# A change to a kernel

A Trainium2 kernel in raw Bass. Each change is traced through the code before it is run; then its result is given, and at the end why.

## The inputs

From the reference program:

~~~python
D_MODEL = 2048
BATCH = 1
SEQ = 256
DEPTH = 1
DEC_BATCH = 8
DEC_SEQ = 4
PAST_LEN = 256
PAGE_SIZE = 128
GDN_HEADS = 8
GDN_DK = 128
GDN_DV = 128
GDN_CONV = 4
GDN_CHUNK = 64
GDN_QK_W = GDN_HEADS * GDN_DK
GDN_V_W = GDN_HEADS * GDN_DV
DSA_HEADS = 8
DSA_KV_HEADS = 2
DSA_HEAD_DIM = 128
IDX_HEADS = 8
IDX_DIM = 64
IDX_SCALE = IDX_HEADS ** -0.5 * IDX_DIM ** -0.5
DSA_TOPK = 256
Q_BLOCK = 128
ROPE_THETA = 500000.0
ROPE_FRACTION = 4
D_FF = 5632
FFN_CONV = 3
NORM_EPS = 1e-6
kernel_name = "hybrid_gdn_dsa_convffn_decode_step"
~~~

The reference program's inputs, by name, type and shape:

~~~text
x_prompt: float32 [1, 256, 2048]
x_sample: float32 [8, 4, 2048]
c_prompt: float32 [1, 2048]
c_sample: float32 [8, 2048]
cache_k: float32 [1, 20, 128, 2, 128]
cache_v: float32 [1, 20, 128, 2, 128]
cache_idx_k: float32 [1, 20, 128, 64]
page_table: int32 [8, 2]
state_gdn: float32 [1, 8, 8, 128, 128]
state_gdn_conv: float32 [1, 8, 3, 3072]
state_ffn_conv: float32 [1, 8, 2, 11264]
w_ada: float32 [1, 2048, 12288]
b_ada: float32 [1, 12288]
g_norm1: float32 [1, 2048]
w_in: float32 [1, 2048, 10328]
w_gdn_conv: float32 [1, 4, 3072]
a_log: float32 [1, 8]
dt_bias: float32 [1, 8]
g_gdn_norm: float32 [1, 128]
w_gdn_out: float32 [1, 1024, 2048]
w_dsa_out: float32 [1, 1024, 2048]
w_o: float32 [1, 2048, 2048]
g_norm2: float32 [1, 2048]
w_up: float32 [1, 2048, 11264]
w_ffn_conv: float32 [1, 3, 11264]
b_ffn_conv: float32 [1, 11264]
w_down: float32 [1, 5632, 2048]
g_final: float32 [2048]
~~~

## The kernel

This version passes the check below. Parts that the changes do not touch are left out, as marked.

~~~python
from contextlib import ExitStack
import numpy as np
import concourse.bass as bass
from concourse import mybir
P = 128
D_MODEL, SEQ, DB, TS = 2048, 256, 8, 4
PAGE, PAST, NPOOL = 128, 256, 20
H, DK, CONV = 8, 128, 4
QH, KV, HD = 8, 2, 128
IH, ID = 8, 64
D_FF, FCONV = 5632, 3
ROPE_THETA, EPS = 500000.0, 1e-6
# ... lines 13 to 26 left out
LV = 7
# ... lines 28 to 137 left out
def constants():
# ... lines 139 to 144 left out
    c["lev"] = np.stack([((i >> (l + 1)) == (j >> (l + 1))) & (((i >> l) & 1) == 1) & (((j >> l) & 1) == 0)
                         for l in range(LV)], 1).astype(f)
# ... lines 147 to 189 left out
CONST_SIZE = {"ident": P, "ones": P, "folds": TB * NCP, "eps": 1, "one": 1, "neg": P, "lev": LV * P, "neg_s": P, "lev_s": 2 * P, "pnm": NS, "maskb": DB * NS,
# ... lines 191 to 194 left out
def decoder_step(nc, A, O):
# ... lines 196 to 199 left out
    with ctx:
# ... lines 201 to 220 left out
        lev = cv["lev"].rearrange("p (l i) -> p l i", l=LV)
# ... lines 222 to 301 left out
        kt_c = jp.take("kt_c", [P, DB, KV, L_S])
        p_tm = jp.take("p_tm", [P, 2, DB, P])
        sc_p = jp.take("sc_p", [P, P + SEQ])
        wk_p = Place(jp.at - 4 * (P + SEQ) - 4 * 2 * DB * P).take("wk_p", [P, P + SEQ])
        assert jp.at <= z_at
        zp = Place(z_at)
        sm_a = zp.take("sm_a", [H, N])
        sm_b = zp.take("sm_b", [H, N])
        sm_t = zp.take("sm_t", [H, 2, N])
        rel = zp.take("rel", [P, 4, SEQ])
        assert zp.at <= dsa_at
        tp = Place(tail_at)
        v_c = tp.take("v_c", [P, DB, PAST // PAGE, KV * HD])
        iqm = tp.take("iqm", [P, 2, DB // 2, IH // 2, NS])
        np_ = Place(rows_at)
        sq = np_.take("sq", [P, 2, N])
        ht_at = np_.at
        hs = Place(ht_at).take("hs", [P, KT, NS])
        np_.at += 4 * HB * N
        hf = np_.take("hf", [P, HB, SEQ])
        amul = np_.take("amul", [P, KT, NC])
        c_f = np_.take("c_f", [P, KT, NCP])
        gp = Place(ring_at + 2 * 4 * KS * CT * P)
        bt = gp.take("bt", [P, 2, 4, P])
        tt = gp.take("tt", [P, 8, P])
        dec = Place(gp.at).take("dec", [P, 4, P])
        x_p = gp.take("x_p", [P, 4, P])
        kend = gp.take("kend", [P, 4, P])
        nv = gp.take("nv", [P, 4, P])
        assert gp.at <= rest_at
        sq_ = Place(rest_at)
        sqp = sq_.take("sqp", [P, 2 * H, SEQ])
        sqs = sq_.take("sqs", [P, 2 * H, NS])
        assert sq_.at <= qkv_at
        gq = Place(tail_at)
        st = gq.take("st", [P, 2, DB, P])
        rows_q = Place(gq.at).take("rows_q", [H, 4, H, NS])
        kmask = gq.take("kmask", [P, DB, P])
        qkd = gq.take("qkd", [P, 4, P])
        o_t = gq.take("o_t", [P, 4, P])
        u_t = gq.take("u_t", [P, 2, P])
        st_p = gq.take("st_p", [P, 2, P])
        st_fin = gq.take("st_fin", [P, 2, P])
        r_1 = gq.take("r_1", [P, 2, P])
        gs = Place(dead_at)
        kqv = gs.take("kqv", [P, 3, P])
        e_s = Place(gs.at).take("e_s", [P, P])
        x_s = gs.take("x_s", [P, P])
        qkd_s = gs.take("qkd_s", [P, P])
        bt_s = gs.take("bt_s", [P, 2, P])
        tt_s = gs.take("tt_s", [P, 2, P])
        nv_s = gs.take("nv_s", [P, P])
        ks_c = gs.take("ks_c", [P, 2, P])
        r_s = gs.take("r_s", [P, P])
        u_s = gs.take("u_s", [P, P])
        o_s = gs.take("o_s", [P, P])
        junk = gs.take("junk", [P, P])
        assert gs.at <= dead_end, (gs.at, dead_end)
        NT = 2 * H + 2
        sm = Place(small_at)
        tb = sm.take("tb", [P, 8, NT])
        ln_t = sm.take("ln_t", [P, 2, NT])
        ik_t = sm.take("ik_t", [P, NT])
        fb = sm.take("fb", [P, 2, DB])
        eend = sm.take("eend", [P, H * DB + 2 * H])
        em = sm.take("em", [H, 2, H])
        ssq = sm.take("ssq", [P, 4])
        rsq = sm.take("rsq", [P, 4])
        ssq_s = sm.take("ssq_s", [P, 1])
# ... lines 371 to 376 stand in the diff
        rows_m = rows[:, 1:3, 0:SEQ]
        mix = Place(qkv_at + 2 * H * N * 4).take("mix_hi", [P, KT, N], f32r)
        fa = Place(qkv_at)
        act_hi = fa.take("act_hi", [P, 4 * FC, N], f32r)
        act_lo = fa.take("act_lo", [P, 4 * FC, N], f32r)
        assert fa.at <= dsa_at
        fp = Place(dsa_at)
        y_g = fp.take("y_g", [P, CT, N])
        y_v = fp.take("y_v", [P, CT, N])
        ftl = fp.take("ftl", [P, 2 * FT, HI_F])
        fpt = fp.take("fpt", [P, 2 * FT, FCONV - 1])
        assert fp.at <= rows_at
        fh = Place(np_.at)
        hcx = fh.take("hcx", [P, 2 * FT, NS])
        htmp = Place(ht_at).take("htmp", [P, 2 * FT, DB])
        for q_ in (pl, gq, tp, fh):
            assert q_.at <= nc.sbuf_usable_end, (q_.at, nc.sbuf_usable_end)
        bank = [ctx.enter_context(nc.psum_tensor(f"bank{i}", [P, 512], f32)) for i in range(8)]
        def sem(name):
            return ctx.enter_context(nc.semaphore(name))
        raw_in = [sem(f"raw_in{i}") for i in range(RAW)]
        raw_free = [sem(f"raw_free{i}") for i in range(RAW)]
        hi_ready = sem("hi_ready")
        lo_ready, lo_dve = sem("lo_ready"), sem("lo_dve")
        ring_free = sem("ring_free")
        cond_cp = sem("cond_cp")
        cond_done = sem("cond_done")
        grp_free = [sem(f"grp_free{i}") for i in range(4)]
        c_in = sem("c_in")
        const_in, x_in, out_done = sem("const_in"), sem("x_in"), sem("out_done")
        x_back = [sem("x_back0"), sem("x_back1")]
        c_ready = sem("c_ready")
        sq_ready, sq_used, ssq_ready, rs_ready = sem("sq_ready"), sem("sq_used"), sem("ssq_ready"), sem("rs_ready")
        xr_ready, sq_sum = sem("xr_ready"), sem("sq_sum")
        x_in2 = sem("x_in2")
        h_t, h_hi_ready, h_lo_ready = sem("h_t"), sem("h_hi_ready"), sem("h_lo_ready")
        hs_t, hs_hi, hs_lo = sem("hs_t"), sem("hs_hi"), sem("hs_lo")
        conv_w, conv_y, conv_used, conv_z = sem("conv_w"), sem("conv_y"), sem("conv_used"), sem("conv_z")
        small_done = sem("small_done")
        row_dve, row_act = sem("row_dve"), sem("row_act")
        G = {n: sem("gdn_" + n) for n in (
            "pe rq tr sq ssq ln rowm e dec kend nv t bt xs us s1c r1 o rs on ot og oh ol spout").split()}
        Q = {n: sem("quad_" + n) for n in "pe kqv e dec nv t bt xs ksc r us o rs on up og oh ol".split()}
        sin, sout = [sem("quad_sin0"), sem("quad_sin1")], [sem("quad_sout0"), sem("quad_sout1")]
        g_steps = ["bc", "kt", "vt"] + [f"{n}{l}" for l in range(LV) for n in ("x", "dt")] + ["u0", "s1", "ks", "u1", "s2"]
        g_pe = lambda u, what: len(g_steps) * u + g_steps.index(what) + 1
        q_steps = ["kt", "vt", "x0", "dt0", "x1", "dt1", "kss", "", "", "", "kt2", "u", "oc", "ss"] + 7 * [""] + ["ot"]
        q_pe = lambda s, what, n=0: len(q_steps) * s + q_steps.index(what) + 1 + n
        ada_free, pd_done, mix_part, mix_cast = sem("ada_free"), sem("pd_done"), sem("mix_part"), sem("mix_cast")
        X = {n: sem("dsa_" + n) for n in (
            "load raw rot rotd v l8 iwt iwd sw idx rel acc iqm sidx srel ssc newk ikl kvl vt vtd clr qm "
            "s m p pn pt ptm pts o on ot end outd").split()}
        g_sig, mix_done = sem("g_sig"), sem("mix_done")
        x_done = sem("x_done")
        tap_done, tap_used, y_done, sil_done = sem("tap_done"), sem("tap_used"), sem("y_done"), sem("sil_done")
        act_done, act_hi_done, act_ready, down_done = sem("act_done"), sem("act_hi_done"), sem("act_ready"), sem("down_done")
        hist_in, hist_z = sem("hist_in"), sem("hist_z")
        y_ready = sem("y_ready")
        used = [0] * 4
        gbase = {}
        for name, groups, sets in (("ada1", KT // CT, 2), ("in", N_IN, 2), ("go", KT // CT, 4), ("wo", KT // CT, 3),
                                   ("up0", 16, 2), ("dn0", 8, 2), ("up1", 16, 2), ("dn1", 8, 2), ("up2", 12, 2), ("dn2", 8, 2)):
            gbase[name] = list(used)
            for s_ in range(sets):
                used[s_] += (groups - s_ + sets - 1) // sets
        def grp(name, sets, g, i=0, per=0):
            return g % sets, gbase[name][g % sets] + g // sets + i * (per // sets)
        stretches, uses = [], [0] * RAW
        for first, end, size in ((0, BASE["in"], RAW), (BASE["in"], BASE["ada2"], RAW_I), (BASE["mix"], BASE["go"], RAW_M), (BASE["go"], NSLOTS, RAW)):
# ... lines 446 to 592 left out
        def _(act):
# ... lines 594 to 681 left out
            def first_norms():
# ... lines 683 to 685 left out
                A_(tb[:, T_N, :], ln_t[:, 0, :], ACT.Exp, scale=0.5)
                A_(ik_t[:, :], ln_t[:, 0, :], ACT.Exp, scale=-1.0)
                A_(tb[:, T_C, :], ln_t[:, 1, :], ACT.Exp, scale=-0.5).then_inc(G["ln"], 1)
# ... lines 689 to 839 left out
            def pair_norm(u):
                act.wait_ge(G["o"], u + 1)
                unused = [r_1[:, 0, :], r_1[:, 1, :], st_p[:, 0, :], st_p[:, 1, :]]
                for ch in range(4):
                    A_(unused[ch], o_t[:, ch, :], ACT.Square, scale=t_p(T_C, u, ch), accum_out=ssq[:, ch:ch + 1])
# ... lines 845 to 853 left out
            def pair_act(u, k):
# ... lines 855 to 857 left out
                if k in range(2, 2 + 2 * LV, 2):
                    l = (k - 2) // 2
                    act.wait_ge(G["pe"], g_pe(u, f"x{l}"))
                    if l == 0:
                        act.wait_ge(G["bt"], LV * u + 2)
                    A_(x_p[:, :, :].rearrange("p c n -> p (c n)"), bank[3][:, :], ACT.Copy).then_inc(G["xs"], 1)
# ... lines 864 to 873 left out
            def quad_act(s, k):
# ... lines 875 to 880 left out
                if k in (2, 4):
                    act.wait_ge(Q["pe"], q_pe(s, f"x{k // 2 - 1}"))
                    A_(x_s[:, :], bank[7][:, 2 * P:3 * P], ACT.Copy).then_inc(Q["xs"], 1)
# ... lines 884 to 1031 left out
        def _(dve):
            V = nc.vector
            T_, S_, STT, CP = V.tensor_tensor, V.tensor_scalar, V.scalar_tensor_tensor, V.tensor_copy
# ... lines 1035 to 1044 left out
            def cond_bias(m):
# ... lines 1046 to 1048 left out
                T_(halves(ada), bank[2 * (m % 2) + 1][:, 0:CT * 2 * NCP].rearrange("p (c q n) -> p q c n", c=CT, q=2)[:, :, :, 0:NC],
                   vec[:, V_BADA:V_BADA + 2 * KT].rearrange("p (q k) -> p q k", q=2)[:, :, k:k + CT].unsqueeze(3).to_broadcast([P, 2, CT, NC]),
                   ALU.add).then_inc(grp_free[m % 2], 1)
                dve.drain()
                STT(amul[:, k:k + CT, :], ada[:, KT + k:KT + k + CT, :], 1.0, vec[:, V_G1 + k:V_G1 + k + CT].unsqueeze(2).to_broadcast([P, CT, NC]),
                    ALU.add, ALU.mult).then_inc(h_t, 1)
            def add_squares(q):
                t = 4 * q
                dve.wait_ge(sq_ready, q + 1)
                T_(sq1[:, t:t + 2, :], sq1[:, t:t + 2, :], sq1[:, t + 2:t + 4, :], ALU.add)
                dve.drain()
                T_(sq1[:, t, :], sq1[:, t, :], sq1[:, t + 1, :], ALU.add).then_inc(sq_sum, 1)
# ... lines 1061 to 1070 left out
            def samples(b):
# ... lines 1072 to 1075 left out
                T_(tb4(hs[:, k, :]), tb4(hs[:, k, :]), of_b(ada[:, k, 1:NC]), ALU.add).then_inc(hs_t, 1)
# ... lines 1077 to 1112 left out
            def scale_shift(n, sub):
                gcol = V_G1 if n == 0 else V_G2
                g_b = vec[:, gcol:gcol + KT].unsqueeze(2).to_broadcast([P, KT, NC])
                STT(amul[:, :, :], ada[:, (3 * sub + 1) * KT:(3 * sub + 2) * KT, :], 1.0, g_b, ALU.add, ALU.mult)
# ... lines 1117 to 1124 left out
                T_(tb_(hs[:, :, :]), tb_(hs[:, :, :]), of_b(ada[:, 3 * sub * KT:(3 * sub + 1) * KT, 1:NC]), ALU.add).then_inc(hs_t, 1)
                for k in range(KT):
                    dve.wait_ge(h_lo_ready, n * KT + k + 1)
                    STT(hf[:, k % HB, :], x[:, k, 0:SEQ], amul[:, k, 0:1], bank[7][:, 0:SEQ], ALU.mult, ALU.mult).then_inc(h_t, 1)
# ... lines 1129 to 1145 left out
            def sin_part(n):
# ... lines 1147 to 1152 left out
                for t_, c in tiles:
                    T_(t_, t_, bank[4 + c][:, 0:N], ALU.add)
                dve.drain()
                dve.sem_inc(X["rotd"], 1)
            def rows_part():
                dve.wait_ge(row_act, 1)
                STT(sm_t[:, 1, :], sm_t[:, 0, :], 0.0, sm_a[:, :], ALU.max, ALU.add)
                S_(sm_b[:, :], sm_b[:, :], 1.0, None, ALU.add)
                dve.drain()
                V.memset(sm_t[:, 0, :], 1.0)
                S_(sm_t[:, 1, :], sm_t[:, 1, :], heads_v[:, 0:1], -1.0, ALU.mult, ALU.mult)
                V.reciprocal(rows[:, 1, :], sm_b[:, :])
                dve.drain()
                for c in range(2):
                    V.tensor_tensor_scan(rows[:, 0, c * P:(c + 1) * P], sm_t[:, 0, 0:P], sm_t[:, 1, c * P:(c + 1) * P], 0.0,
                                         ALU.mult, ALU.add)
                CP(rows[:, 0, SEQ:SEQ + DB], sm_t[:, 1, SEQ:SEQ + DB])
                for t in range(1, TS):
                    dve.drain()
                    o_ = SEQ + t * DB
                    T_(rows[:, 0, o_:o_ + DB], rows[:, 0, o_ - DB:o_], sm_t[:, 1, o_:o_ + DB], ALU.add)
                dve.drain()
                for c in range(2):
                    S_(rows[:, 3, c * P:(c + 1) * P], rows[:, 0, c * P:(c + 1) * P], rows[:, 0, (c + 1) * P - 1:(c + 1) * P], None, ALU.subtract)
                T_(rows[:, 3, SEQ:].rearrange("p (t b) -> p t b", b=DB), rows[:, 0, SEQ:].rearrange("p (t b) -> p t b", b=DB),
                   rows[:, 0, N - DB:N].unsqueeze(1).to_broadcast([H, TS, DB]), ALU.subtract).then_inc(row_dve, 1)
            def accumulate(m):
# ... lines 1180 to 1183 left out
                if h_ == 0:
                    S_(out_, in_, w_, None, ALU.mult)
                else:
                    STT(out_, in_, w_, out_, ALU.mult, ALU.add)
# ... lines 1188 to 1214 left out
            def prompt_bias():
                T_(wk_p[:, :], wk_p[:, :], sc_p[:, :], ALU.not_equal)
                dve.drain()
                S_(sc_p[:, 0:P], causal[:, 0, 0:P], 0.0, None, ALU.is_gt)
                S_(sc_p[:, P:], causal[:, 1, :], 0.0, None, ALU.is_gt)
# ... lines 1220 to 1222 left out
                S_(bias_p[:, :], wk_p[:, :], BIG, -BIG, ALU.mult, ALU.add)
                dve.drain()
            def sample_bias():
# ... lines 1226 to 1234 left out
                S_(s_, causal_s, 0.0, None, ALU.is_gt)
# ... lines 1236 to 1238 left out
                S_(bias_s[:, :], w_, BIG, -BIG, ALU.mult, ALU.add)
# ... lines 1240 to 1246 left out
            def scores_part(u):
                dve.wait_ge(X["s"], u + 1)
                if u < KV:
                    T_(s_s[:, :], bank[4][:, 0:L_S], bias_s[:, :], ALU.add)
# ... lines 1251 to 1253 left out
                    S_(stat[:, 0, 2:3], stat[:, 2, 2:3], -(HD ** -0.5), None, ALU.mult)
# ... lines 1255 to 1262 left out
                T_(s_p[:, :], bank[4][:, 0:P + SEQ], bias_p[:, :], ALU.add)
# ... lines 1264 to 1267 left out
                S_(stat[:, 0, 0:2], stat[:, 2, 0:2], -(HD ** -0.5), None, ALU.mult)
# ... lines 1269 to 1279 left out
            def out_part(u):
                dve.wait_ge(X["o"], u + 1)
                if u < KV:
                    V.reciprocal(stat[:, 3, 2:3], stat[:, 1, 2:3])
                    dve.drain()
                    S_(o_n[:, 0, :], bank[6][:, 0:P], stat[:, 3, 2:3], None, ALU.mult)
                else:
                    V.reciprocal(stat[:, 3, 0:2], stat[:, 1, 0:2])
                    dve.drain()
                    for c in range(2):
                        S_(o_n[:, c, :], bank[6][:, c * P:(c + 1) * P], stat[:, 3, c:c + 1], None, ALU.mult)
# ... lines 1291 to 1303 left out
                    CP(do_r[:, h, 0:SEQ], bank[7][:, 0:SEQ])
                    dve.drain()
                    T_(do_r[:, LO_TILE[h], 0:SEQ], bank[7][:, 0:SEQ], do_r[:, h, 0:SEQ].bitcast(f32), ALU.subtract)
                dve.drain()
                dve.sem_inc(X["end"], 1)
            def history():
                dve.wait_ge(const_in, 80)
                h0, h1, h2 = (ccx[:, :, m * DB:(m + 1) * DB] for m in range(CONV - 1))
                wq = lambda w_: vec[:, V_WC + w_ * QKV_T:V_WC + (w_ + 1) * QKV_T].unsqueeze(2).to_broadcast([P, QKV_T, DB])
                T_(h0, h0, wq(0), ALU.mult)
                T_(ctmp[:, :, :], h1, wq(1), ALU.mult)
                dve.drain()
                T_(h0, h0, ctmp[:, :, :], ALU.add)
                T_(h1, h1, wq(0), ALU.mult)
                dve.drain()
                T_(ctmp[:, :, :], h2, wq(2), ALU.mult)
                dve.drain()
                T_(h0, h0, ctmp[:, :, :], ALU.add)
                dve.drain()
                T_(ctmp[:, :, :], h2, wq(1), ALU.mult)
                T_(h2, h2, wq(0), ALU.mult)
                dve.drain()
                T_(h1, h1, ctmp[:, :, :], ALU.add)
                dve.drain()
            def conv_taps(n):
                bs, _ = grp("in", 2, n)
                g = n - N_QKV
                t, y = 2 * g, cy[:, g % 2, :, :]
                w_of = lambda c, w_: vec[:, t + c + V_WC + w_ * QKV_T:t + c + V_WC + w_ * QKV_T + 1]
                dve.wait_ge(conv_w, g + 1)
                for c in range(CT):
                    STT(y[:, c, SEQ:], bank[2 * bs + c][:, SEQ:N], w_of(c, 3), ccx[:, t + c, :], ALU.mult, ALU.add)
                for m in range(1, CONV):
                    for c in range(CT):
                        STT(y[:, c, m:SEQ], bank[2 * bs + c][:, 0:SEQ - m], w_of(c, 3 - m), y[:, c, m:SEQ], ALU.mult, ALU.add)
                    if m == 1:
                        dve.drain()
                    for c in range(CT):
                        STT(y[:, c, SEQ + m * DB:], bank[2 * bs + c][:, SEQ:N - m * DB], w_of(c, 3 - m), y[:, c, SEQ + m * DB:],
                            ALU.mult, ALU.add)
                    dve.drain()
                dve.sem_inc(grp_free[bs], 1)
                dve.sem_inc(conv_y, 1)
            def sample_rows():
                dve.wait_ge(row_act, 2)
                for m in range(4):
                    T_(rows_q[:, m, :, :], rows[:, m, SEQ:].unsqueeze(1).to_broadcast([H, H, NS]),
                       sel[0:H, :].unsqueeze(2).to_broadcast([H, H, NS]), ALU.mult)
                for c in range(2):
                    S_(em[:, c, :], sel[0:H, :], rows[:, 2, c * P + P - 1:c * P + P], None, ALU.mult)
                dve.drain()
                dve.sem_inc(G["rq"], 1)
            def head_rows(u):
                for hh in range(2):
                    last = S_(rows_m[:, hh, :], rows[:, 0, 0:SEQ], sel[0:H, 2 * u + hh:2 * u + hh + 1], None, ALU.mult)
                last.then_inc(G["rowm"], 1)
            def first_tables():
                dve.wait_ge(G["tr"], 1)
                CP(tb[:, 0:4, :].rearrange("p m n -> p (m n)"), bank[6][:, 0:4 * NT])
                CP(eend[:, :], bank[6][:, P:P + H * DB + 2 * H])
                CP(rows[:, 3, 0:SEQ], rows_q[:, 0, :, :].rearrange("p h n -> p (h n)"))
                dve.drain()
                head_rows(0)
                S_(tb[:, T_NE, :], tb[:, T_E, :], -1.0, None, ALU.mult)
                for s in range(2):
                    S_(fb[:, s, :], cv["bcol"], t_q(T_F, s), None, ALU.mult)
                dve.drain()
            def last_tables():
                dve.wait_ge(G["ln"], 1)
# ... lines 1373 to 1378 stand in the diff
            T_(lhs8[:, :, :], sm_iw[:, SEQ:].unsqueeze(1).to_broadcast([IH, IH, NS]),
               sel[0:IH, :].unsqueeze(2).to_broadcast([IH, IH, NS]), ALU.mult)
            dve.drain()
            dve.sem_inc(X["l8"], 1)
            V.memset(vtok_s[:, :], 0.0)
            V.memset(pn_t[:, :], 0.0)
            V.memset(ccx[:, :, HI_S:], 0.0)
            dve.drain()
            dve.sem_inc(X["clr"], 1)
            dve.sem_inc(conv_z, 1)
            sin_part(0)
            cos_part(1)
            rows_part()
            sin_part(1)
            cos_part(2)
            dve.wait_ge(X["iwd"], 1)
            for hg in range(2):
                S_(wsel[:, hg, :].rearrange("p (h n) -> p h n", h=hg_), cv["tsel"].unsqueeze(1).to_broadcast([P, hg_, NS]),
                   iwc[:, hg:hg + 1], None, ALU.mult)
            sin_part(2)
            cos_part(3)
            accumulate(0)
            accumulate(1)
            sin_part(3)
            for m in range(2, IH):
                accumulate(m)
            for m in range(KV):
                CP(kt_c[:, :, m, PAST:L_S], dsa[:, QH + m, SEQ:].rearrange("p (t b) -> p b t", b=DB))
            dve.drain()
            dve.sem_inc(X["newk"], 1)
            accumulate(IH)
            accumulate(IH + 1)
            dve.wait_ge(X["sw"], 32)
            for u in range(2):
                pr = slice(ID * u, ID * (u + 1))
                CP(ik_c[pr, :, PAST:L_S], ikk[pr, SEQ:].rearrange("p (t q u) -> p q u t", q=DB // 2, u=2)[:, :, u, :])
                iqm_half(u)
                accumulate(IH + 2 + 2 * u)
                accumulate(IH + 3 + 2 * u)
            dve.drain()
            dve.sem_inc(X["iqm"], 1)
            accumulate(2 * IH - 2)
            accumulate(2 * IH - 1)
            cos_part(5)
            T_(sc_p[:, 0:P], sc_p[:, 0:P], causal[:, 0, 0:P], ALU.min)
            T_(sc_p[:, P:], sc_p[:, P:], causal[:, 1, :], ALU.min)
            dve.drain()
            prompt_rounds(0, 2)
            sin_part(5)
            prompt_rounds(2, 4)
            cos_part(6)
            prompt_rounds(4, 6)
            sin_part(6)
            prompt_rounds(6, TOPK_P // 8)
            cos_part(7)
            dve.wait_ge(X["ssc"], 1)
            T_(sc_s[:, :], bank[6][:, 0:L_S], causal_s, ALU.min)
            dve.drain()
            prompt_bias()
            sin_part(7)
            sample_rounds(0, 2)
            cos_part(8)
            sample_rounds(2, 5)
            sin_part(8)
            sample_rounds(5, TOPK_P // 8)
            sample_bias()
            mask_q(0)
            for n in range(U_0, N_IN + 1):
                u = n - U_0
# ... lines 1448 to 1473 left out
            def mix_copy(g):
                wait_fill(dve, A_LAST[g])
                if g >= TB and g % TB == 0:
                    dve.wait_ge(cond_done, KT // CT + g // TB)
                q = 32 * (g % TB)
                CP(cond_t[q:q + 2 * NCP, :], bank[2][0:2 * NCP, 0:CT * P]).then_inc(cond_cp, 1)
            def mix_bias(g):
                t = 2 * KT + CT * TB * g
                qc = lambda a: a.rearrange("p (q c) n -> p q c n", c=CT)
                dve.wait_ge(cond_done, KT // CT + g + 1)
                T_(qc(ada[:, t:t + CT * TB, :]),
                   bank[7][:, TURN_COL:TURN_COL + CT * TB * NCP].rearrange("p (c q n) -> p q c n", c=CT, q=TB)[:, :, :, 0:NC],
                   qc(vec[:, V_BADA + t:V_BADA + t + CT * TB].unsqueeze(2).to_broadcast([P, CT * TB, NC])), ALU.add).then_inc(ada_free, 1)
            def gated_sparse(j):
                what, m, _ = D_GROUPS[D_LAST[j]]
                if what != "ds":
                    return
                wait_fill(dve, j)
                dve.wait_ge(g_sig, m + 1)
                for c in range(CT):
                    last = T_(pd[:, CT * m + c, :], bank[c][:, 0:N], pd[:, CT * m + c, :], ALU.mult)
                last.then_inc(pd_done, 1)
            def pair_scale(u):
                dve.wait_ge(G["rs"], u + 1)
                for ch in range(4):
                    S_(o_t[:, ch, :], o_t[:, ch, :], rsq[:, ch:ch + 1], t_p(T_C, u, ch), ALU.mult, ALU.mult)
                dve.drain()
                dve.sem_inc(G["on"], 1)
            def pair_gate(u):
                dve.wait_ge(G["ot"], u + 1)
                for hh in range(2):
                    h = 2 * u + hh
                    last = STT(z[:, h, 0:SEQ], bank[5][:, hh * SEQ:(hh + 1) * SEQ], vec[:, V_GN:V_GN + 1], z[:, h, 0:SEQ], ALU.mult, ALU.mult)
                last.then_inc(G["og"], 1)
            def pair_lo(u):
                dve.wait_ge(G["oh"], u + 1)
                T_(og[:, H + 2 * u:H + 2 * u + 2, 0:SEQ], z[:, 2 * u:2 * u + 2, 0:SEQ],
                   og[:, 2 * u:2 * u + 2, 0:SEQ].bitcast(f32), ALU.subtract).then_inc(G["ol"], 1)
            ch4 = lambda a: a.rearrange("p (c n) -> p c n", c=4)
            def level_mask(l):
                T_(bt[:, l % 2, :, :], ch4(bank[6][:, :]), lev[:, l, :].unsqueeze(1).to_broadcast([P, 4, P]), ALU.mult).then_inc(G["bt"], 1)
            def pair_dve(u, k):
                if k == 0:
                    dve.wait_ge(G["pe"], g_pe(u, "bc"))
                    for ch in range(4):
                        last = STT(dec[:, ch, :], bank[3][:, ch * P:(ch + 1) * P], t_p(T_GC, u, ch), cv["neg"], ALU.subtract, ALU.min)
                    last.then_inc(G["e"], 1)
                    dve.wait_ge(G["pe"], g_pe(u, "kt"))
                    for ch in range(4):
                        last = S_(kend[:, ch, :], bank[4][:, ch * P:(ch + 1) * P], t_p(T_F, u, ch), None, ALU.mult)
                    last.then_inc(G["kend"], 1)
                    d0 = tb[:, T_D, 0:2 * H].rearrange("p (c h) -> p h c", c=2)[:, 2 * u:2 * u + 2, :]
                    for m in range(2):
                        last = T_(tt[:, 4 * m:4 * m + 4, :].rearrange("p (h c) n -> p h c n", h=2),
                                  ident.unsqueeze(1).unsqueeze(1).to_broadcast([P, 2, 2, P]),
                                  d0.unsqueeze(3).to_broadcast([P, 2, 2, P]), ALU.mult)
                    last.then_inc(G["t"], 1)
                    dve.wait_ge(G["dec"], u + 1)
                    T_(bank[6][:, :], bank[6][:, :], dec[:, :, :].rearrange("p c n -> p (c n)"), ALU.mult)
                    dve.drain()
                    level_mask(0)
                if k == 1:
                    dve.wait_ge(G["pe"], g_pe(u, "vt"))
                    for ch in range(4):
                        last = S_(nv[:, ch, :], bank[4][:, ch * P:(ch + 1) * P], t_p(T_N, u, ch), None, ALU.mult)
                    last.then_inc(G["nv"], 1)
                    T_(qkd[:, :, :].rearrange("p c n -> p (c n)"), bank[5][:, :], dec[:, :, :].rearrange("p c n -> p (c n)"), ALU.mult)
                    level_mask(1)
                if k in range(4, 2 * LV, 2):
                    dve.wait_ge(G["pe"], g_pe(u, f"x{k // 2 - 2}"))
# ... lines 1544 to 1551 stand in the diff
                if k == 4 and u + 1 < NPAIR:
                    head_rows(u + 1)
                if k == 17:
                    dve.wait_ge(G["pe"], g_pe(u, "s1"))
                    CP(st_p[:, :, :].rearrange("p h n -> p (h n)"), bank[3][:, 0:2 * P]).then_inc(G["s1c"], 1)
                    for hh in range(2):
                        CP(o_t[:, 2 * hh, :], bank[4][:, 2 * hh * P:(2 * hh + 1) * P])
                if k == 18:
                    dve.wait_ge(G["pe"], g_pe(u, "ks"))
                    for hh in range(2):
                        last = STT(r_1[:, hh, :], bank[5][:, hh * P:(hh + 1) * P], t_p(T_NE, u, 2 * hh + 1), nv[:, 2 * hh + 1, :],
                                   ALU.mult, ALU.add)
                    last.then_inc(G["r1"], 1)
                    for hh in range(2):
                        S_(o_t[:, 2 * hh + 1, :], bank[5][:, (2 + hh) * P:(3 + hh) * P], t_p(T_E, u, 2 * hh + 1), None, ALU.mult)
                if k == 20:
                    dve.wait_ge(G["pe"], g_pe(u, "s2"))
                    if u:
                        dve.wait_ge(G["spout"], 16 * u)
                    for hh in range(2):
                        h = 2 * u + hh
                        STT(st_fin[:, hh, :], st_p[:, hh, :], eend[:, H * DB + H + h:H * DB + H + h + 1],
                            bank[3][:, (2 + hh) * P:(3 + hh) * P], ALU.mult, ALU.add)
                        last = T_(o_t[:, 2 * hh + 1, :], o_t[:, 2 * hh + 1, :], bank[4][:, (2 * hh + 1) * P:(2 * hh + 2) * P], ALU.add)
                    last.then_inc(G["o"], 1)
                if u and k == 5:
                    pair_scale(u - 1)
                if u and k == 15:
                    pair_gate(u - 1)
                if u and k == 18:
                    pair_lo(u - 1)
            def quad_dve(s, k):
                col = lambda m: bank[7][:, m * P:(m + 1) * P]
                if k == 0:
                    dve.wait_ge(Q["pe"], q_pe(s, "kt"))
                    STT(e_s[:, :], col(0), t_q(T_GC, s), cv["neg_s"], ALU.subtract, ALU.min).then_inc(Q["e"], 1)
                    for m in range(2):
                        last = S_(tt_s[:, m, :], ident, t_q(T_D, s), None, ALU.mult)
                    last.then_inc(Q["t"], 1)
                    T_(kmask[:, :, :], col(3).unsqueeze(1).to_broadcast([P, DB, P]), fb[:, s, :].unsqueeze(2).to_broadcast([P, DB, P]), ALU.mult)
                    dve.wait_ge(Q["dec"], s + 1)
                    T_(col(1), col(1), e_s[:, :], ALU.mult)
                    T_(qkd_s[:, :], col(2), e_s[:, :], ALU.mult)
                    dve.drain()
                    T_(bt_s[:, :, :], col(1).unsqueeze(1).to_broadcast([P, 2, P]), lev_s, ALU.mult).then_inc(Q["bt"], 1)
                if k == 1:
                    dve.wait_ge(Q["pe"], q_pe(s, "vt"))
                    S_(nv_s[:, :], col(0), t_q(T_N, s), None, ALU.mult).then_inc(Q["nv"], 1)
                if k == 3:
                    dve.wait_ge(Q["pe"], q_pe(s, "dt0"))
                    tv = tt_s[:, :, :].rearrange("p m n -> p (m n)")
                    T_(tv, tv, bank[7][:, 0:2 * P], ALU.subtract).then_inc(Q["t"], 1)
                if k == 5:
                    dve.wait_ge(Q["pe"], q_pe(s, "dt1"))
                    T_(tt_s[:, 0, :], tt_s[:, 0, :], col(0), ALU.subtract).then_inc(Q["t"], 1)
                if k == 9:
                    dve.wait_ge(Q["pe"], q_pe(s, "kss", 3))
                    CP(ks_c[:, :, :].rearrange("p m n -> p (m n)"), bank[7][:, 0:2 * P]).then_inc(Q["ksc"], 1)
                if k == 10:
                    dve.wait_ge(Q["pe"], q_pe(s, "kt2"))
                    S_(o_s[:, :], col(3), t_q(T_E, s), None, ALU.mult)
                    STT(r_s[:, :], col(2), t_q(T_NE, s), nv_s[:, :], ALU.mult, ALU.add).then_inc(Q["r"], 1)
                if k == 12:
                    dve.wait_ge(Q["pe"], q_pe(s, "oc"))
                    T_(o_s[:, :], o_s[:, :], col(1), ALU.add).then_inc(Q["o"], 1)
                if k == 14:
                    dve.wait_ge(Q["rs"], s + 1)
                    S_(o_s[:, :], o_s[:, :], rsq_s[:, :], t_q(T_C, s), ALU.mult, ALU.mult).then_inc(Q["on"], 1)
                if 13 <= k < 21:
                    m = k - 13
# ... lines 1622 to 1624 left out
                    for b in range(4):
                        sb = st[:, hq % 2, 4 * (m % 2) + b, :]
                        e_at = (4 * s + hq) * DB + 4 * (m % 2) + b
                        last = STT(sb, sb, eend[:, e_at:e_at + 1], col(b), ALU.mult, ALU.add)
                    last.then_inc(Q["up"], 1)
                if k == 21:
                    dve.wait_ge(Q["pe"], q_pe(s, "ot"))
                    zs = z[:, 4 * s:4 * s + 4, SEQ:]
                    STT(zs, col(0).rearrange("p (h n) -> p h n", h=4), vec[:, V_GN:V_GN + 1], zs, ALU.mult, ALU.mult).then_inc(Q["og"], 1)
# ... lines 1634 to 1667 left out
            for m in range(KT // CT):
# ... lines 1669 to 1673 left out
                for c in range(CT):
                    last = T_(bank[2 * bs + c][:, 0:N], bank[2 * bs + c][:, 0:N], pd[:, CT * m + c, :], ALU.add)
# ... lines 1676 to 1682 left out
            def residual(bs, t, gate_tile):
                tb = lambda a: a.rearrange("p (t b) -> p t b", b=DB)
                for c in range(CT):
                    xt, gt = row(x[:, ds(t + c, 1), :]), row(ada[:, ds(gate_tile + (t + c), 1), :])
                    STT(xt[:, 0:SEQ], bank[2 * bs + c][:, 0:SEQ], gt[:, 0:1], xt[:, 0:SEQ], ALU.mult, ALU.add)
                for c in range(CT):
                    gt, ps = row(ada[:, ds(gate_tile + (t + c), 1), :]), bank[2 * bs + c][:, SEQ:N]
                    T_(tb(ps), tb(ps), gt[:, 1:NC].unsqueeze(1).to_broadcast([P, TS, DB]), ALU.mult)
                dve.drain()
                for c in range(CT):
                    xt = row(x[:, ds(t + c, 1), :])
                    T_(xt[:, SEQ:], xt[:, SEQ:], bank[2 * bs + c][:, SEQ:N], ALU.add)
# ... lines 1695 to 1702 left out
            T_(h_old, h_old, htmp[:, :, :], ALU.add)
# ... lines 1704 to 1716 left out
            def taps(name, g, y, t, n_tap, i, per):
# ... lines 1718 to 1722 left out
                for c in range(CT):
                    STT(y[:, c, SEQ:], ps(c)[:, SEQ:N], w_of(c, 2), row(hcx[:, ds(t + c, 1), :]), ALU.mult, ALU.add)
                for c in range(CT):
                    STT(y[:, c, 1:SEQ], ps(c)[:, 0:SEQ - 1], w_of(c, 1), y[:, c, 1:SEQ], ALU.mult, ALU.add)
                dve.drain()
                for c in range(CT):
                    STT(y[:, c, SEQ + DB:], ps(c)[:, SEQ:N - DB], w_of(c, 1), y[:, c, SEQ + DB:], ALU.mult, ALU.add)
                for c in range(CT):
                    STT(y[:, c, 2:SEQ], ps(c)[:, 0:SEQ - 2], w_of(c, 0), y[:, c, 2:SEQ], ALU.mult, ALU.add)
                dve.drain()
                for c in range(CT):
                    STT(y[:, c, SEQ + 2 * DB:], ps(c)[:, SEQ:N - 2 * DB], w_of(c, 0), y[:, c, SEQ + 2 * DB:], ALU.mult, ALU.add)
                dve.drain()
                dve.sem_inc(grp_free[bs], 1)
            def up_pair(name, half, first, i):
# ... lines 1738 to 1745 left out
                for c in range(CT):
                    last = STT(bank[6 + c][:, 0:N], y_v[:, c, :], vec[:, ds(t + (c + FT + V_BF), 1)], bank[4 + c][:, 0:N], ALU.add, ALU.mult)
# ... lines 1748 to 1765 left out
            with dve.Fori(0, KT // 2) as i:
                for s_ in range(2):
                    k = i * 2 + s_
                    xt = row(x[:, ds(k, 1), :])
                    last = STT(xt, xt, vec[:, ds(k + V_GF, 1)], bank[7][:, 0:N], ALU.mult, ALU.mult)
# ... lines 1771 to 1773 left out
        def _(pe):
# ... lines 1775 to 2053 left out
            def quad_read(s, k):
                return {0: (Q["bt"], s + 1), 1: (Q["nv"], s + 1), 2: (Q["xs"], 2 * s + 1), 3: (Q["t"], 3 * s + 2), 4: (Q["xs"], 2 * s + 2),
# ... lines 2056 to 2060 left out
                if g:
                    pe.wait_ge(ada_free, g)
                for c in range(CT):
                    last = MM(bank[7][:, TURN_COL + c * TB * NCP:TURN_COL + (c + 1) * TB * NCP], cond_t[:, c * P:(c + 1) * P],
                              cv["folds"], start=True, stop=True)
                last.then_inc(cond_done, 1)
            dh, dl = (lambda k: do_r[:, k, :]), (lambda k: do_r[:, LO_TILE[k], :])
            def fill(j, done):
                kind, i = KIND[j]
                if kind == "A":
                    g, s_ = divmod(i, KT // KS)
                    if s_ == 0:
                        pe.wait_ge(cond_cp, 2 * KT // CT + g + 2)
                    cond_slot("mix", bank[2], j, s_)
                else:
                    n, s_ = D_SLOTS[i]
                    what, m, size = D_GROUPS[n]
                    if i == 0:
                        bs, cnt = grp("in", 2, N_IN - 1)
                        pe.wait_ge(grp_free[bs], cnt + 2)
                    elif s_ == 0:
                        before, m0, _ = D_GROUPS[n - 1]
                        if before == "ds":
                            pe.wait_ge(pd_done, m0 + 1)
                        else:
                            pe.wait_ge(g_sig, m0 + 1 + (KT // CT if before == "gg" else 0))
                    a_hi, a_lo = (dh, dl) if what == "ds" else (hh, hl)
                    slot("mix", j, lambda k: a_hi(s_ * KS + k), lambda k: a_lo(s_ * KS + k), (bank[0], bank[1]), s_ == 0, s_ == size - 1)
                if j in TURN_AT:
                    fill_turn(TURN_AT[j], done)
            blk = lambda n, ch: bank[n][:, ch * P:(ch + 1) * P]
            def pair_back(u):
                pe.wait_ge(G["on"], u + 1)
                for ch in range(4):
                    ins = tr(blk(5, ch), o_t[:, ch, :], P)
                ins.then_inc(G["ot"], 1)
            def pair_pe(u, k):
                part = lambda t, ch: qkv[:, t + 2 * u + ch // 2, (ch % 2) * P:(ch % 2 + 1) * P]
                if k == 0:
                    pe.wait_ge(G["rowm"], u + 1)
                    if u:
                        pe.wait_ge(G["o"], u)
                    else:
                        bs, cnt = grp("in", 2, N_IN - 2)
                        pe.wait_ge(grp_free[bs], cnt + 2)
                    for h_ in range(2):
                        ins = MM(bank[3][:, h_ * SEQ:(h_ + 1) * SEQ], ones[0:H, :], rows_m[:, h_, :], start=True, stop=True)
                    ins.then_inc(G["pe"], 1)
                    for ch in range(4):
                        MM(blk(6, ch), part(H, ch), part(H, ch), start=True, stop=True)
                        MM(blk(5, ch), part(H, ch), part(0, ch), start=True, stop=True)
                    for ch in range(4):
                        ins = tr(blk(4, ch), part(H, ch), P)
                    ins.then_inc(G["pe"], 1)
                if k == 1:
                    pe.wait_ge(G["kend"], u + 1)
                    for ch in range(4):
                        ins = tr(blk(4, ch), part(2 * H, ch), P)
                    ins.then_inc(G["pe"], 1)
                if k in range(2, 2 + 2 * LV, 2):
                    l = (k - 2) // 2
                    pe.wait_ge(G["t"], (LV + 1) * u + l + 1)
                    pe.wait_ge(G["bt"], LV * u + l + 1)
                    for ch in range(4):
                        ins = MM(blk(3, ch), bt[:, l % 2, ch, :], tt[:, 4 + ch, :], start=True, stop=True)
                    ins.then_inc(G["pe"], 1)
                if k in range(3, 3 + 2 * LV, 2):
                    l = (k - 3) // 2
                    pe.wait_ge(G["xs"], LV * u + l + 1)
                    if l == 0:
# ... lines 2131 to 2137 stand in the diff
                if u and k == 15:
                    pair_back(u - 1)
                if k == 16:
                    pe.wait_ge(G["t"], (LV + 1) * (u + 1))
                    pe.wait_ge(G["nv"], u + 1)
                    for h_ in range(2):
                        ins = MM(blk(6, h_), tt[:, 2 * h_, :], nv[:, 2 * h_, :], start=True, stop=True)
                    ins.then_inc(G["pe"], 1)
                if k == 17:
                    pe.wait_ge(G["us"], 2 * u + 1)
                    for h_ in range(2):
                        MM(blk(3, h_), kend[:, 2 * h_, :], u_t[:, h_, :], start=True, stop=True)
                    for h_ in range(2):
                        ins = MM(blk(4, 2 * h_), qkd[:, 2 * h_, :], u_t[:, h_, :], start=True, stop=True)
                    ins.then_inc(G["pe"], 1)
                if k == 18:
                    pe.wait_ge(G["s1c"], u + 1)
                    if u:
                        pe.wait_ge(G["og"], u)
                    for h_ in range(2):
                        MM(blk(5, h_), part(H, 2 * h_ + 1), st_p[:, h_, :], start=True, stop=True)
                    for h_ in range(2):
                        ins = MM(blk(5, 2 + h_), part(0, 2 * h_ + 1), st_p[:, h_, :], start=True, stop=True)
                    ins.then_inc(G["pe"], 1)
                if k == 19:
                    pe.wait_ge(G["r1"], u + 1)
                    for h_ in range(2):
                        ins = MM(blk(6, 2 + h_), tt[:, 2 * h_ + 1, :], r_1[:, h_, :], start=True, stop=True)
                    ins.then_inc(G["pe"], 1)
                if k == 20:
                    pe.wait_ge(G["us"], 2 * u + 2)
                    for h_ in range(2):
                        MM(blk(3, 2 + h_), kend[:, 2 * h_ + 1, :], u_t[:, h_, :], start=True, stop=True)
                        ins = MM(blk(4, 2 * h_ + 1), qkd[:, 2 * h_ + 1, :], u_t[:, h_, :], start=True, stop=True)
                    ins.then_inc(G["pe"], 1)
            def quad_pe(s, k):
                v2 = lambda a, b: a.rearrange("p m (t b) -> p m t b", b=DB)[:, :, :, b]
                if k == 0:
                    pe.wait_ge(Q["kqv"], s + 1)
                    pe.wait_ge(G["rowm"], 1)
                    if s:
                        pe.wait_ge(Q["og"], s)
                    else:
                        pe.wait_ge(G["ln"], 1)
                    MM(blk(7, 0), ones[0:H, :], gc_q(s), start=True, stop=True)
                    MM(bank[7][:, P:3 * P].rearrange("p (m n) -> p m n", m=2), kqv[:, 0, :], kqv[:, 0:2, :], start=True, stop=True)
                    tr(blk(7, 3), kqv[:, 0, :], P).then_inc(Q["pe"], 1)
                if k == 1:
                    pe.wait_ge(Q["bt"], s + 1)
                    tr(blk(7, 0), kqv[:, 2, :], P).then_inc(Q["pe"], 1)
                if k in (2, 4):
                    l = k // 2 - 1
                    pe.wait_ge(Q["t"], 3 * s + l + 1)
                    pe.wait_ge(Q["nv"], s + 1)
                    MM(blk(7, 2), bt_s[:, l, :], tt_s[:, 1, :], start=True, stop=True).then_inc(Q["pe"], 1)
                if k == 3:
                    pe.wait_ge(Q["xs"], 2 * s + 1)
                    MM(blk(7, 0), x_s[:, :], tt_s[:, 0, :], start=True, stop=True)
                    MM(blk(7, 1), tt_s[:, 0, :], x_s[:, :], start=True, stop=True).then_inc(Q["pe"], 1)
                if k == 5:
                    pe.wait_ge(Q["xs"], 2 * s + 2)
                    MM(blk(7, 0), x_s[:, :], tt_s[:, 0, :], start=True, stop=True).then_inc(Q["pe"], 1)
                if 6 <= k < 10:
                    pe.wait_ge(Q["t"], 3 * s + 3)
                    hq = k - 6
                    pe.wait_ge(sin[hq % 2], 16 * (4 * s + 1 + hq // 2))
                    cols = slice(NS * hq, NS * (hq + 1))
                    for b in range(DB):
                        ins = MM(v2(bank[7][:, 0:2 * P].rearrange("p (m n) -> p m n", m=2)[:, :, cols], b), st[:, hq % 2, b, :],
                                 v2(kqv[:, 0:2, cols], b), start=True, stop=True)
# ... lines 2208 to 2297 left out
    I = {k: np.asarray(v) for k, v in inputs.items()}
# ... lines 2299 to 2377 left out
~~~

## The check

Each version is built for the chip and then run in the instruction-level simulator with its race detector on. The run must end, and the outputs must be finite and agree with the reference within bounds. A version can fail by a data race, a semaphore race, a deadlock, NaN or inf, wrong values, a read of memory that it has not written, or a refusal by the build. The simulator fills memory that was never written with NaN and refuses most reads of bytes that still belong to an earlier tile. The race detector takes semaphore waits and drains, with what follows from them, as order. Queue order serves between TensorE's matmuls and transposes, except in the row-tile case below; on another engine it does not order a compute instruction's write after an earlier compute instruction's read, whatever the distance. It also counts as data races, when nothing orders them, two engines on one PSUM bank and 32-partition quadrant, reads included; two matmuls from different row tiles of one tiling mode into one bank and quadrant; and two Pool instructions in which different Q7 cores both read or both write the same 16 partitions, the cores being counted from each operand's start partition. A wait on an engine's compute instruction covers its earlier compute instructions. Most reads of SBUF or PSUM bytes last written under another tensor's name are refused, padding included.

## Change 1, to the kernel above

~~~diff
--- before.py
+++ after.py
@@ -371,6 +371,7 @@
         rsq_s = sm.take("rsq_s", [P, 1])
         assert sm.at <= rows_at
         T_GC, T_B, T_E, T_F, T_N, T_C, T_D, T_NE = range(8)
+        T_ND = T_B
         t_q = lambda q, s: tb[:, q, 2 * H + s:2 * H + s + 1]
         t_p = lambda q, u, ch: tb[:, q, (ch % 2) * H + 2 * u + ch // 2:(ch % 2) * H + 2 * u + ch // 2 + 1]
         gc_q = lambda s: rows[:, 3, 0:2 * P].rearrange("p (q n) -> p q n", q=2)[:, s, :]
@@ -1373,6 +1374,8 @@
                 T_(tb[:, T_D, :], ik_t[:, :], tb[:, T_B, :], ALU.mult)
                 S_(tb[:, T_C, :], tb[:, T_C, :], DK ** -0.5, None, ALU.mult)
                 dve.drain()
+                S_(tb[:, T_ND, :], tb[:, T_D, :], -1.0, None, ALU.mult)
+                dve.drain()
             dve.wait_ge(const_in, 64)
             cos_part(0)
             dve.sem_inc(small_done, 1)
@@ -1544,8 +1547,12 @@
                     level_mask(k // 2)
                 if k in range(3, 3 + 2 * LV, 2):
                     l = (k - 3) // 2
+                    if l == 0:
+                        dve.wait_ge(G["xs"], LV * u + 1)
+                        for ch in range(4):
+                            STT(tt[:, 4 + ch, :], bank[3][:, ch * P:(ch + 1) * P], t_p(T_ND, u, ch), tt[:, 4 + ch, :], ALU.mult, ALU.add)
                     dve.wait_ge(G["pe"], g_pe(u, f"dt{l}"))
-                    for m in range(2 if l < LV - 1 else 1):
+                    for m in range(2 if 0 < l < LV - 1 else 1):
                         tv = tt[:, 4 * m:4 * m + 4, :].rearrange("p c n -> p (c n)")
                         last = T_(tv, tv, bank[4 + m][:, :], ALU.subtract)
                     last.then_inc(G["t"], 1)
@@ -2131,7 +2138,7 @@
                         pe.wait_ge(G["bt"], LV * u + 2)
                     for ch in range(4):
                         ins = MM(blk(4, ch), x_p[:, ch, :], tt[:, ch, :], start=True, stop=True)
-                    if l < LV - 1:
+                    if 0 < l < LV - 1:
                         for ch in range(4):
                             ins = MM(blk(5, ch), tt[:, ch, :], x_p[:, ch, :], start=True, stop=True)
                     ins.then_inc(G["pe"], 1)
~~~

### Trace

1. The diff, hunk by hunk.
- Hunk 1: `T_ND = T_B`, a second name for row 1 of `tb`; no new space.
- Hunk 2: `last_tables` gains a VectorE write of `-tb[:, T_D, :]` into row 1, and a drain.
- Hunk 3: `pair_dve` at k = 3 gains a wait on `G["xs"]` and four STTs that read `bank[3]`, `tb` row 1 and `tt[:, 4:8]` and write `tt[:, 4:8]`; the subtract of `bank[5]` goes at l = 0.
- Hunk 4: `pair_pe` at k = 3 drops the four matmuls into `bank[5]`; no wait is removed and `G["pe"]` still rises once.

2. Row 1 of `tb`. `first_tables` writes rows 0 to 3 under the name `tb`. `T_(tb[:, T_D, :], ik_t, tb[:, T_B, :])` reads row 1 and writes row 6; the `dve.drain()` after it orders both before the new `S_`. The added drain orders the write before the STTs. No printed line reads `T_B` later. Whether a left-out line does is not visible.

3. Values at l = 0. At k = 0 both `tt[:, 0:4]` and `tt[:, 4:8]` become `ident * d0`, a diagonal D. The removed matmul gave `tt[ch].T @ x_p[ch]`, which is row p of X times d[p], and the subtract left D − d[p]·X. The STT computes `bank[3] * (−d[p]) + tt`, and `x_p` is a copy of `bank[3]`. `d0` at (h, c) is column c·8 + 2u + h; `t_p` gives (ch % 2)·8 + 2u + ch // 2, and ch = 2h + c. For u = 1, ch = 3 both give 11. The values agree.

4. Operands. One tensor input comes from PSUM, the scalar is a `[P, 1]` SBUF pointer, the output is fp32 SBUF. The Trainium skill, page PSUM — Partial Sum Buffer, allows VectorE at most one tensor input from PSUM, pointer scalars not counted. All operands start at partition 0, so the instruction is legal.

5. Is the new read of `bank[3]` after TensorE's write and apart from ScalarE's read? ScalarE waits for `x0`, then copies `bank[3]` with `.then_inc(G["xs"], 1)`, 7 times per pair. The wait `LV * u + 1` is 1 at u = 0, 8 at u = 1, 22 at u = 3: the l = 0 copy each time. The next increment follows `x1`, which needs VectorE's k = 3, so only that copy meets the wait.

6. Does the next write of `bank[3]` overtake the STTs? `x1` waits `G["t"] >= 8u + 2` (2, 10, 26). k = 0 gives 8u + 1 and `last.then_inc(G["t"], 1)` at k = 3 gives 8u + 2. `last` is now the m = 0 subtract, issued after the STTs, and a wait on it covers the earlier VectorE instructions. The same wait orders `x1`'s read of `tt[:, 4 + ch]`, and ScalarE's next copy follows `x1`.

7. The STT's neighbours on `tt[:, 4:8]`. VectorE's k = 0 write carries `G["t"]` = 8u + 1; `x0` waits on it, ScalarE waits on `x0`, VectorE waits on `G["xs"]`. That chain orders the k = 0 write and `x0`'s read before the STT. The `dt0` matmuls read `tt[:, 0:4]` only. The following subtract touches `tt[:, 0:4]` and `bank[4]`, which are disjoint. The l = 1 subtract on `tt[:, 4:8]` waits for `dt1`, behind `x1`, behind 8u + 2.

8. `bank[5]` without the l = 0 write. VectorE reads it at k = 1 for `qkd`, then `level_mask(1)` raises `G["bt"]` to 7u + 2. The first later write is now `dt1` at k = 5. `pe.wait_ge(G["bt"], LV * u + 2)` stays at k = 3, and k = 4 waits for the same value, so the read is finished. The l = 1 matmuls use `start=True` over all four blocks, and the subtract reads only those fresh values. At l = 6 the count is 1 as before.

9. Deadlock? The new wait needs ScalarE's copy, which needs `x0` and `G["bt"] >= 7u + 2`, supplied by VectorE at k = 0 and k = 1. VectorE's next wait, `dt0`, already depended on the same `G["xs"]` value through TensorE, so no new cycle forms. Counts on `G["t"]`, `G["pe"]` and `G["xs"]` are unchanged.

10. Weighing. No printed line shows a fault. The riskiest new access is VectorE's read of `bank[3]`, closed on the ScalarE side by `dve.wait_ge(G["xs"], LV * u + 1)` and on the TensorE side by `pe.wait_ge(G["t"], (LV + 1) * u + l + 1)`. What remains is a possible left-out reader of row 1 of `tb`. The version should pass.

Verdict before the run: it passes the check (chance of passing: 90 in 100).

### Result

The version passed the check. It also gave the right result on a Trainium2 chip.

## Why change 1 passed

A near version failed with a data race:

~~~text
PsumBankConflict: PSUM bank conflict (core 0): DVE READ(bank3) and the earlier Activation READ(bank3) both use PSUM bank 3, partitions 0-31, and nothing orders them: the earlier instruction is Activation instruction #655 and engine DVE is only synchronized with Activation instructions through #654.
Prior Instruction I-4183 : ACT Activation wait:S[gdn_bt]>=23 out=[dt.float32@x_p_127_set:[[512, 128], [1, 512]]] in=[dt.float32@bank3_set:[[512, 128], [1, 512]], 0, 1, 0] func=ActivationFunctionType.Copy  update:S[gdn_xs]++1
[cut]
~~~

From that version to this one:

~~~diff
--- before.py
+++ after.py
@@ -1549,4 +1549,5 @@
                     l = (k - 3) // 2
                     if l == 0:
+                        dve.wait_ge(G["xs"], LV * u + 1)
                         for ch in range(4):
                             STT(tt[:, 4 + ch, :], bank[3][:, ch * P:(ch + 1) * P], t_p(T_ND, u, ch), tt[:, 4 + ch, :], ALU.mult, ALU.add)
~~~

The change makes VectorE a second reader of the `x0` result in `bank[3]`, beside ScalarE's copy into `x_p`. The deciding rule is in the Trainium skill, page PSUM — Partial Sum Buffer: two engines on one bank and 32-partition quadrant at once raise `PSUM_COLLISION`, reads against reads included. The check counts it as a race.

The added line `dve.wait_ge(G["xs"], LV * u + 1)` keeps the readers apart. ScalarE's copy ends in `.then_inc(G["xs"], 1)`, seven times per pair, so 1, 8, 15 and 22 are the l = 0 copies. That copy waits for `x0`, so the STTs also follow TensorE's write. `x1` rewrites the bank only after `G["t"]` reaches 8u + 2, which the subtract after the STTs supplies.

The near version lacks this wait, so its STTs come before any k = 3 wait. The message names DVE READ(bank3) against Activation READ(bank3): I-4183 writes `x_p`, updates `gdn_xs`, and waits `gdn_bt >= 23`, which is `LV * u + 2` at u = 3, l = 0. The VectorE instruction is cut from the message; it is likely one of the new STTs. Message and skill page agree. The near version on a chip: not run.

The trace in hindsight. Step 5 decided it, with step 6 closing the rewrite of `bank[3]` by `x1`. The doubt of steps 2 and 10, a left-out reader of row 1 of `tb`, is settled by the correct outputs: no such reader disturbs them. Step 9's "no new cycle" needs no left-out line, since only the STTs stand between the new wait and the `dt0` wait, which already needed the same copy; the run ended, which agrees. Step 5's use of u = 3 rested on the unprinted `NPAIR`; the near version's wait value 23 confirms that u = 3 runs.

To carry over. When a change adds a VectorE read of a PSUM bank and quadrant that ScalarE already reads, check that something orders the two reads, as here a wait on the semaphore that ScalarE's read increments, since being after the matmul does not separate two readers. Then check that the bank's next matmul waits on an increment carried by the new read or by a later VectorE compute instruction, or on one issued behind a drain.
